# A change to a kernel

A Trainium2 kernel in Tile for eight cores. Each change is traced through the code before it is run; then its result is given, and at the end why.

## The inputs

From the reference program:

~~~python
D_MODEL = 1024
BATCH = 1
SEQ = 1024
DEPTH = 2
CHUNK = 64
EPS = 1e-6
HEAD_DV = 64
RWKV_WIDTH = D_MODEL // 2
RWKV_HEADS = RWKV_WIDTH // HEAD_DV
RWKV_N = HEAD_DV
RWKV_DECAY_LORA = 64
RWKV_AAA_LORA = 64
RWKV_MV_LORA = 32
RWKV_GATE_LORA = 128
RWKV_GN_EPS = 64e-5
GLA_WIDTH = D_MODEL // 4
GLA_HEADS = GLA_WIDTH // HEAD_DV
GLA_DK = HEAD_DV // 2
GLA_GATE_LORA = 16
GLA_GATE_TAU = 16.0
RET_WIDTH = D_MODEL - RWKV_WIDTH - GLA_WIDTH
RET_HEADS = RET_WIDTH // HEAD_DV
RET_DK = HEAD_DV // 2
ROPE_BASE = 10000.0
MIX_WIDTH = RWKV_WIDTH + GLA_WIDTH + RET_WIDTH
IN_SIZES = (RWKV_WIDTH, RWKV_WIDTH, RWKV_WIDTH,
            GLA_HEADS * GLA_DK, GLA_HEADS * GLA_DK, GLA_WIDTH, GLA_WIDTH,
            RET_HEADS * RET_DK, RET_HEADS * RET_DK, RET_WIDTH, RET_WIDTH)
D_IN = sum(IN_SIZES)
D_FF = -(-8 * D_MODEL // (3 * 256)) * 256
kernel_name = 'hymba_rwkv7_gla_retnet_adaln_trunk'
~~~

The reference program's inputs, by name, type and shape, before any split over the cores:

~~~text
x: bfloat16 [1, 1024, 1024]
c: bfloat16 [1, 1024]
ada_w: bfloat16 [2, 1024, 6144]
ada_b: bfloat16 [2, 6144]
norm1_g: bfloat16 [2, 1024]
norm2_g: bfloat16 [2, 1024]
w_in: bfloat16 [2, 1024, 3072]
w_out: bfloat16 [2, 1024, 1024]
rk_mu_rkv: bfloat16 [2, 3, 512]
rk_mu_x: bfloat16 [2, 3, 1024]
rk_w0: bfloat16 [2, 512]
rk_w1: bfloat16 [2, 1024, 64]
rk_w2: bfloat16 [2, 64, 512]
rk_a0: bfloat16 [2, 512]
rk_a1: bfloat16 [2, 1024, 64]
rk_a2: bfloat16 [2, 64, 512]
rk_g1: bfloat16 [2, 1024, 128]
rk_g2: bfloat16 [2, 128, 512]
rk_k_k: bfloat16 [2, 512]
rk_k_a: bfloat16 [2, 512]
rk_r_k: bfloat16 [2, 8, 64]
rk_ln_g: bfloat16 [2, 512]
rk_ln_b: bfloat16 [2, 512]
rk_mu_v: bfloat16 [1, 1024]
rk_v0: bfloat16 [1, 512]
rk_v1: bfloat16 [1, 1024, 32]
rk_v2: bfloat16 [1, 32, 512]
gla_a1: bfloat16 [2, 1024, 16]
gla_a2: bfloat16 [2, 16, 128]
gla_ab: bfloat16 [2, 128]
gla_ln_g: bfloat16 [2, 64]
ffn_w_gate: bfloat16 [2, 1024, 2816]
ffn_w_up: bfloat16 [2, 1024, 2816]
ffn_w_down: bfloat16 [2, 2816, 1024]
norm_f_g: bfloat16 [1024]
~~~

## The kernel

This version passes the check below. Parts that the changes do not touch are left out, as marked.

~~~python
import ml_dtypes
import numpy as np
import concourse.bass as bass
from concourse import mybir
BF = mybir.dt.bfloat16
F32 = mybir.dt.float32
AF = mybir.ActivationFunctionType
OP = mybir.AluOpType
ALL = [list(range(8))]
D, S, T, L = 1024, 1024, 128, 2
EPS = 1e-6
GN_EPS = 64e-5
C0 = 0.6065306597126334
def input_shard_spec():
    return {
        "ada_w": (None, None, ("core_a", "core_b", "hbm")),
        "ada_b": (None, ("core_a", "core_b", "hbm")),
    }
def _consts():
    i = np.arange(128)
    row, col = i[:, None], i[None, :]
    same64 = (row // 64) == (col // 64)
    parts = {}
    parts["ident"] = (row == col)
    parts["mean"] = np.full((128, 128), 1.0 / 1024)
    parts["bsum"] = same64
    parts["cent"] = (row == col) - same64 / 64.0
    parts["bmean"] = same64 / 64.0
    parts["swap"] = (row // 32 == col // 32) & ((row % 32) == ((col % 32) + 16) % 32)
    parts["m2"] = -1.0 * (col < row)
    parts["nu"] = -1.0 * (row < col)
    parts["up"] = row <= col
    parts["zero"] = 0.0 * row * col
    for b in (1, 2, 4, 8, 16, 32):
        parts["o%d" % b] = (row // (2 * b) == col // (2 * b)) & ((row // b) % 2 == (b == 1)) & ((col // b) % 2 == (b != 1))
    parts["gml"] = row <= col
    parts["gmu"] = (row > col) & same64
    parts["hm"] = np.arange(4)[None, :] == (i // 32)[:, None]
    parts["id2"] = (i[:, None] % 64) == np.arange(64)[None, :]
    parts["scan"] = np.ones((128, 128))
    off, arrs, o = {}, [], 0
    for k, v in parts.items():
        v = np.asarray(v, np.float32)
        off[k] = (o, v.shape[1])
        o += v.shape[1]
        arrs.append(v)
    cb = np.concatenate(arrs, axis=1).astype(ml_dtypes.bfloat16)
    lg = np.log1p(-(2.0 ** (-5.0 - np.arange(4, dtype=np.float64))))
    hp = np.repeat(np.arange(4), 32)
    sc = 32.0 ** -0.5
    dm = []
    for h in range(4):
        m, n = row, col
        ex = np.where(same64, np.abs(n - m), n - m)
        dm.append(np.where(same64 | (n > m), np.exp(lg[h] * ex), 0.0) * sc)
    n = np.arange(128)[None, :]
    qdec = np.exp(lg[hp][:, None] * (n + 1)) * sc
    kdec = np.exp(lg[hp][:, None] * (127 - n))
    g128 = np.exp(lg[hp] * 128)[:, None]
    cf = np.concatenate(dm + [qdec, kdec, g128], axis=1).astype(np.float32)
    half = 16
    inv = (10000.0 ** (-np.arange(half, dtype=np.float32) / half)).astype(np.float32)
    ang = np.arange(S, dtype=np.float32)[:, None] * inv[None, :]
    d = np.arange(128) % 32
    cos = np.cos(ang).T[d % 16]
    sin = np.sin(ang).T[d % 16] * np.where(d < 16, -1.0, 1.0)[:, None]
    rope = np.stack([cos, sin], axis=0).astype(np.float32)
    sel = np.zeros((8, 128, 16), np.float32)
    for p in range(8):
        if p > 0:
            sel[p, :, p - 1] = 1.0
            sel[p, :, 8] = 1.0
    return cb, off, cf, rope, sel
class InOrder:
    def __init__(self, tc, eng, dep):
        self.tc, self.eng, self.dep, self.on, self.last = tc, eng, dep, False, None
    def __getattr__(self, name):
        f = getattr(self.eng, name)
        if not callable(f):
            return f
        def call(*a, **k):
            i = f(*a, **k)
            if hasattr(i, "ins"):
                if self.on and self.last is not None:
                    self.tc.add_manual_dep(i.ins, self.last.ins.name, self.dep, reason="program order")
                self.last = i
            return i
        return call
def kernel(tc, ins, outs):
    nc = tc.nc
    NOSYNC = mybir.DependencyInfo(mybir.DependencyClass.NoSync, mybir.DependencyReason.DATA)
    V, A, P, G = InOrder(tc, nc.vector, NOSYNC), InOrder(tc, nc.scalar, NOSYNC), InOrder(tc, nc.tensor, NOSYNC), nc.gpsimd
    cb_np, coff, cf_np, rope_np, sel_np = _consts()
    cb_d = nc.inline_tensor(cb_np, name="c_bf")
    cf_d = nc.inline_tensor(cf_np, name="c_f")
    rope_d = nc.inline_tensor(rope_np, name="c_rope")
    sel_d = nc.inline_tensor(sel_np, name="c_sel")
    pid = nc.sync.partition_id()
    pv_id = nc.vector.partition_id()
    import contextlib
    es = contextlib.ExitStack()
    with es:
        cpool = es.enter_context(tc.tile_pool(name="const", bufs=1))
        wring = es.enter_context(tc.tile_pool(name="wring", bufs=11))
        lpool = es.enter_context(tc.tile_pool(name="lora", bufs=1))
        apool = es.enter_context(tc.tile_pool(name="act", bufs=1))
        wk = es.enter_context(tc.tile_pool(name="wk", bufs=2))
        pp = es.enter_context(tc.tile_pool(name="ps", bufs=7, space=bass.MemoryType.PSUM))
        pk = es.enter_context(tc.tile_pool(name="pk", bufs=1, space=bass.MemoryType.PSUM))
        def psum(dt=F32):
            return pp.tile([128, 512 if dt == F32 else 1024], dt, name="ps", tag="ps")
        share = {
            "xt": "s1", "yr": "s1", "lc": "s1", "vd": "s2", "rn": "s2", "xrow": "s3", "kf": "s4", "lg": "tw", "bg": "ta", "tg": "gep", "orb": "qkb", "s0": "rot", "gall0": "kx", "gall1": "ta", "gs": "kd", "rst": "s4",
            "dh": "s3", "kks": "s3", "ot": "s3", "obf": "rr",
            "bon": "s5", "yb": "s5", "attr": "s1", "ysq": "s6", "attg0": "s6", "osq": "s7", "attg1": "s7", "sg": "sht",
            "rt1": "sht", "rt2": "sht", "pl0": "ob0", "pl1": "ob1", "y0": "kkr", "emr": "tw", "sge": "epr", "sve": "s3", "gcp": "gcpt",
        }
        def work(shape, dt, name, bufs=None):
            tag = share.get(name, name)
            b = 2 if tag in ("ob0", "ob1", "sht") else bufs
            return wk.tile(shape, dt, name=name, tag=tag, bufs=b)
        def bc(ap, n):
            return ap.unsqueeze(2).to_broadcast([ap.shape[0], ap.shape[1], n])
        def bm(ap, n):
            return ap.unsqueeze(1).to_broadcast([ap.shape[0], n, ap.shape[1]])
        def v4(ap):
            return ap.rearrange("p (m t) -> p m t", t=128)
        keep = pk.tile([128, 512], F32, name="keep")
        wz = cpool.tile([128, 512], BF, name="wz")
        V.memset(wz[:], 0.0)
        def warm(ap, n):
            for _ in range(n):
                P.matmul(keep[:, 0:ap.shape[-1]], wz[:, 0:128], ap, start=True, stop=True, skip_group_check=True)
        SETS = {AF.Ln: "natural_log_exp_and_others", AF.Exp: "natural_log_exp_and_others",
                AF.Tanh: "silu_and_others", AF.Silu: "silu_and_others"}
        phase = {"set": None, "load": None, "users": []}
        def act_phase(name, after=()):
            ld = A.preload_act_table_set(name)
            for u in after:
                tc.add_manual_dep(ld.ins, u.ins.name, NOSYNC, reason="table order")
            for u in phase["users"]:
                tc.add_manual_dep(ld.ins, u.ins.name, NOSYNC, reason="table order")
            phase.update(set=name, load=ld, users=[])
        def act(out, in_, func, **kw):
            assert SETS[func] == phase["set"]
            i = A.activation(out, in_, func, **kw)
            tc.add_manual_dep(i.ins, phase["load"].ins.name, NOSYNC, reason="table order")
            phase["users"].append(i)
            return i
        NLE, SIL = "natural_log_exp_and_others", "silu_and_others"
        dmas = []
        depth = [4]
        def wload(out, in_):
            ins_ = nc.sync.dma_start(out=out, in_=in_)
            if len(dmas) >= depth[0]:
                tc.add_manual_dep(
                    ins_.ins, dmas[-depth[0]].ins.name,
                    mybir.DependencyInfo(mybir.DependencyClass.Sync, mybir.DependencyReason.DATA),
                    reason="bound the loads in flight",
                )
            dmas.append(ins_)
            return ins_
        cb = cpool.tile([128, cb_np.shape[1]], BF, name="cb")
        cf = cpool.tile([128, cf_np.shape[1]], F32, name="cf")
        def cc(k, a=0, n=None):
            o, w = coff[k]
            return cb[:, o + a:o + a + (n or w)]
        ident = cc("ident")
        rows = [cpool.tile([128, 128], BF, name="rows%d" % i) for i in range(2)]
        pv = [cpool.tile([128, 128], F32, name="pv%d" % i) for i in range(2)]
        V.memset(rows[0][:], 0.0)
        V.memset(rows[1][:], 0.0)
        xt = work([128, 1024], BF, "xt", 1)
        xrow = work([1, 1024], BF, "xrow", 1)
        rope = cpool.tile([128, 2, 128], F32, name="rope")
        sel = cpool.tile([128, 16], F32, name="sel")
        PR = {}
        fill = [0, 0]
        def addrow(i, eng, name, ap, n):
            eng.dma_start(out=rows[i][fill[i]:fill[i] + n, :], in_=ap[:, :])
            PR[name] = (i, fill[i], n)
            fill[i] += n
        def r128(ap):
            return ap.rearrange("l (a b) -> (l a) b", b=128)
        nc.sync.dma_start(out=cb[:, 0:256], in_=cb_d[:, 0:256])
        addrow(0, nc.scalar, "c", r128(ins["c"]), 8)
        addrow(0, nc.scalar, "adab", r128(ins["ada_b"]), 12)
        addrow(0, nc.scalar, "n1", r128(ins["norm1_g"]), 16)
        addrow(0, nc.scalar, "n2", r128(ins["norm2_g"]), 16)
        addrow(0, nc.scalar, "mux", ins["rk_mu_x"].rearrange("l i (a b) -> (l i a) b", b=128), 48)
        addrow(0, nc.scalar, "mu_v", r128(ins["rk_mu_v"]), 8)
        nc.sync.dma_start(out=xt[:], in_=ins["x"][0, bass.ds(pid * 128, 128), :])
        nc.sync.dma_start(out=xrow[:], in_=ins["x"][0, bass.ds((pid * 128 + 1023) % 1024, 1), :])
        nc.sync.dma_start(out=sel[:], in_=sel_d[bass.ds(pid, 1), :, :].rearrange("o p c -> (o p) c"))
        def late_rows():
            addrow(1, G, "mur", ins["rk_mu_rkv"].rearrange("l i (a b) -> (l i a) b", b=128), 24)
            for nm in ("rk_w0", "rk_a0", "rk_k_k", "rk_k_a", "rk_ln_g", "rk_ln_b"):
                addrow(1, G, nm, r128(ins[nm]), 8)
            addrow(1, G, "rk_r_k", ins["rk_r_k"].rearrange("l (a h) n -> (l a) (h n)", h=2), 8)
            addrow(1, G, "v0", r128(ins["rk_v0"]), 4)
            addrow(1, G, "ab", ins["gla_ab"], 2)
            G.dma_start(out=rows[1][fill[1]:fill[1] + 2, 64:128], in_=ins["gla_ln_g"][:, :])
            G.dma_start(out=rows[1][fill[1]:fill[1] + 2, 0:64], in_=ins["gla_ln_g"][:, :])
            PR["glng"] = (1, fill[1], 2)
            fill[1] += 2
            addrow(1, G, "nf", ins["norm_f_g"].rearrange("(a b) -> a b", b=128), 8)
        def prow(l, name, n=1, a=0):
            i, o, tot = PR[name]
            per = tot // 2 if name not in ("c", "nf", "mu_v", "v0") else 0
            o += per * l + a
            return pv[i][:, o:o + n]
        def load_ada(l):
            tiles = []
            for hf in range(2):
                t = wring.tile([128, 4, 768], BF, name="wr", tag="wr")
                wload(t[:], ins["ada_w"][l, hf * 512:(hf + 1) * 512, :].rearrange("(k p) c -> p k c", p=128))
                tiles.append(t)
            return tiles
        adaw0 = load_ada(0)
        def load_cols(ap, c0, n):
            t = wring.tile([128, 8, n], BF, name="wr", tag="wr")
            v = ap.rearrange("(k p) c -> p k c", p=128)
            h = n // 2
            wload(t[:, :, 0:h], v[:, :, c0:c0 + h])
            wload(t[:, :, h:n], v[:, :, c0 + h:c0 + n])
            return t
        def load_win(l, order):
            return {c: load_cols(ins["w_in"][l], c * 512, 512) for c in order}
        def load_lora(l):
            after = dmas[-1] if dmas else None
            def lload(out, in_):
                if l == 0:
                    return wload(out, in_)
                i = nc.sync.dma_start(out=out, in_=in_)
                tc.add_manual_dep(i.ins, after.ins.name, NOSYNC, reason="behind the loads that are needed first")
            c1 = lpool.tile([128, 8, 304], BF, name="lc1")
            for nm, a, n in (("rk_w1", 0, 64), ("rk_a1", 64, 64), ("rk_g1", 128, 128), ("gla_a1", 288, 16)):
                lload(c1[:, :, a:a + n], ins[nm][l].rearrange("(k p) c -> p k c", p=128))
            wa2 = lpool.tile([128, 512], BF, name="wa2")
            g2 = lpool.tile([128, 512], BF, name="g2")
            vg2 = lpool.tile([128, 512], BF, name="vg2")
# ... lines 242 to 249 left out
        def lora_mu(l, c1):
            cm = apool.tile([128, 8, 288], BF, name="lcm", tag="aup")
            for i, (a, n) in enumerate(((0, 64), (64, 64), (128, 128))):
                G.tensor_mul(cm[:, :, a:a + n], c1[:, :, a:a + n], bc(prow(l, "mux", 8, 8 * i), n))
            if l == 1:
                G.tensor_mul(cm[:, :, 256:288], c1[:, :, 256:288], bc(prow(l, "mu_v", 8), 32))
            return cm
# ... lines 257 to 259 left out
        def columns(i):
            ps = psum(BF)
            P.transpose(ps[:, 0:128], rows[i][:], ident)
            V.tensor_copy(pv[i][:], ps[:, 0:128])
        columns(0)
        cs = work([128, 8], F32, "cs", 1)
        cond = cpool.tile([128, 8], BF, name="cond")
# ... lines 267 to 269 left out
        mod = [cpool.tile([128, 48], F32, name="mod%d" % l) for l in range(L)]
        modm = [cpool.tile([128, 6], F32, name="modm%d" % l) for l in range(L)]
        def gather(dst, src, pat):
            with tc.collective(replica_groups=ALL, shared_outs=[dst], sems=1) as c:
                inc = c.remote_dma_broadcast_einops(dst, src, remote_sem=c.sems[0], repeat=pat)
                c.wait_inc(c.sems[0], inc, acquire=[dst])
        def ada_mm(l, tiles, js=range(6), ps=None):
            ps = ps or psum()
            for j in js:
                for k in range(8):
                    P.matmul(ps[:, j:j + 1], tiles[k // 4][:, k % 4, j * 128:(j + 1) * 128], cond[:, k:k + 1],
                             start=(k == 0), stop=(k == 7), skip_group_check=True)
            if js[-1] < 5:
                return ps
            V.tensor_add(modm[l][:], ps[:, 0:6], prow(l, "adab", 6))
        def ada_gather(l):
            gather(mod[l][:].rearrange("p (r f) -> p r f", r=8), modm[l][:], "R p f -> S p R f")
        lw = load_lora(0)
        nc.sync.dma_start(out=cb[:, 256:], in_=cb_d[:, 256:])
        ada_mm(0, adaw0)
        ada_gather(0)
        win = load_win(0, (1, 0, 2))
        nc.sync.dma_start(out=rope[:], in_=rope_d[:, :, bass.ds(pid * 128, 128)].rearrange("c p t -> p c t"))
        nc.sync.dma_start(out=cf[:], in_=cf_d[:, :])
        win.update(load_win(0, (3, 4, 5)))
        lcm = lora_mu(0, lw[0])
        epsc = cpool.tile([128, 3], F32, name="epsc")
# ... lines 297 to 299 left out
        x = cpool.tile([128, 8, 128], F32, name="x")
        xh = cpool.tile([128, 8], F32, name="xh")
# ... lines 302 to 305 left out
        one = cpool.tile([1, 1], BF, name="one")
# ... lines 307 to 312 left out
        def square(k, n=2):
            sq = sqt[0]
            A.activation(sq[:, k, 1:129], x[:, k, :], AF.Square)
            warm(sq[:, k, 1:129], n)
        sqt = [None]
        def new_sq():
            sqt[0] = apool.tile([128, 8, 129], BF, name="sq", tag="ar")
        def rms():
            sq = sqt[0]
            ps = psum()
            for k in range(8):
                P.matmul(ps[:, 0:128], cc("mean"), sq[:, k, 1:129], start=(k == 0), stop=(k == 7))
            rs = work([128, 129], F32, "rs", 1)
            warm(sq[:, 7, 1:129], 12)
            act(rs[:, 1:129], ps[:, 0:128], AF.Ln, bias=epsc[:, 0:1])
            act(rs[:, 1:129], rs[:, 1:129], AF.Exp, scale=-0.5)
            return rs
        def scales(l, nm, isc):
            s = work([128, 8], F32, "scl", 1)
            V.scalar_tensor_tensor(s[:], mod[l][:, isc * 8:isc * 8 + 8], 1.0, prow(l, nm, 8), OP.add, OP.mult)
            return s
        hlast = [None]
        def norm_to_h(rs, s, sh):
            h = apool.tile([128, 8, 129], BF, name="h", tag="h")
            for k in range(8):
                t = work([128, 128], F32, "xnt", 3)
                V.scalar_tensor_tensor(t[:], x[:, k, :], s[:, k:k + 1], rs[:, 1:129], OP.mult, OP.mult)
                last = A.activation(h[:, k, 1:129], t[:], AF.Identity, bias=sh[:, k:k + 1])
            hlast[0] = last
            return h
        def halo_stat(rs):
            sq = sqt[0]
            V.tensor_mul(sq[:, :, 0], xh[:], xh[:])
            ps = psum()
            for k in range(8):
                P.matmul(ps[:, 0:1], cc("mean"), sq[:, k, 0:1], start=(k == 0), stop=(k == 7))
            act(rs[:, 0:1], ps[:, 0:1], AF.Ln, bias=epsc[:, 0:1])
            act(rs[:, 0:1], rs[:, 0:1], AF.Exp, scale=-0.5)
        def halo_h(h, rs, s, sh):
            t = work([128, 8], F32, "hh", 1)
            V.scalar_tensor_tensor(t[:], xh[:], rs[:, 0:1], s[:], OP.mult, OP.mult)
            V.tensor_add(t[:], t[:], sh)
            V.tensor_scalar(h[:, :, 0], t[:], sel[:, 8:9], None, OP.mult)
# ... lines 356 to 358 left out
        vfirst = cpool.tile([128, 4, 128], BF, name="vfirst")
        for l in range(L):
# ... lines 361 to 371 left out
            def wcol(c, k, n=128):
                t = win[c // 512]
                return t[:, k, c % 512:c % 512 + n]
            def proj(ps, c):
                for k in range(8):
                    P.matmul(ps, wcol(c, k), h[:, k, 1:129], start=(k == 0), stop=(k == 7))
            def kproj(hf):
                ps = psum()
                for m2 in range(2):
                    for k in range(8):
                        P.matmul(ps[:, m2 * 129 + 1:m2 * 129 + 129], wcol(512 + (hf * 2 + m2) * 128, k), h[:, k, 1:129], start=(k == 0), stop=(k == 7), skip_group_check=True)
                return ps
            def shift_mu(i, name):
                mu = prow(l, "mur", 4, 4 * i)
                om = work([128, 4], F32, name + "om", 1)
                V.tensor_scalar(om[:], mu, -1.0, 1.0, OP.mult, OP.add)
                return mu, om
            def shifted(i, name):
                mu, om = shift_mu(i, name)
                out = work([128, 4, 128], F32, name, 1)
                for hf in range(2):
                    ps = psum()
                    for m2 in range(2):
                        m = hf * 2 + m2
                        for k in range(8):
                            P.matmul(ps[:, m2 * 129:m2 * 129 + 129], wcol(i * 512 + m * 128, k), h[:, k, :], start=(k == 0), stop=(k == 7))
                    for m2 in range(2):
                        m = hf * 2 + m2
                        A.activation(out[:, m, :], ps[:, m2 * 129 + 1:m2 * 129 + 129], AF.Copy, scale=om[:, m:m + 1])
                        V.scalar_tensor_tensor(out[:, m, :], ps[:, m2 * 129:m2 * 129 + 128], mu[:, m:m + 1], out[:, m, :], OP.mult, OP.add)
                return out
            def lora1s(ps, a, n, first):
                sl = slice(0, 1) if first else slice(1, 128)
                for k in range(8):
                    P.matmul(ps[:, sl], lcm[:, k, a:a + n], dh[:, k, sl], start=False, stop=(k == 7), skip_group_check=True)
# ... lines 407 to 409 left out
            ps1, ps2, ps3 = psum(), psum(), psum()
            parts = [(ps1[:, 0:128], 0, 128), (ps2[:, 0:128], 128, 128), (ps3[0:48, 0:128], 256, 48) if l == 1 else (ps3[32:48, 0:128], 288, 16)]
            for k in range(8):
                for ps, a, n in parts:
                    P.matmul(ps, c1[:, k, a:a + n], h[:, k, 1:129], start=(k == 0), stop=(k == 7), skip_group_check=True)
            mu, om = shift_mu(1, "kx")
            if l == 1:
                xm = work([128, 8, 8], F32, "xm", 1)
                xmi = V.tensor_mul(xm[:], xla[:], bc(sel[:, 0:8], 8))
                V.tensor_reduce(xh[:], xm[:].rearrange("p r f -> p f r"), mybir.AxisListType.X, OP.add)
                halo_stat(rs)
            else:
                halo_h(h, rs, s1, mod[l][:, 0:8])
            act_phase(SIL)
# ... lines 424 to 427 left out
            def lora2_bias(bias, a=0):
                ps = psum()
                ri, o, _ = PR[bias]
                for m in range(4):
                    P.matmul(ps[:, m * 128:(m + 1) * 128], rows[ri][:], ident[:, o + a + m:o + a + m + 1].to_broadcast([128, 128]), start=m == 0, stop=False, skip_group_check=True)
                return ps
            def lora2(w, p0, p1, src, ps=None):
                first = ps is None
                if first:
                    ps = psum()
                for m in range(4):
                    P.matmul(ps[:, m * 128:(m + 1) * 128], w[p0:p1, m * 128:(m + 1) * 128], src[p0:p1, :], start=first, stop=True, skip_group_check=not first)
                return ps
# ... lines 441 to 454 left out
            pz_ = apool.tile([128, 2, 5, 4, 128], BF, name="pz", tag="exa")
            for g in range(2):
                for i in range(5):
                    mi = G.memset(pz_[:, g, i], 0.0)
                    if l == 1:
                        tc.add_manual_dep(mi.ins, xmi.ins.name, mybir.DependencyInfo(mybir.DependencyClass.Sync, mybir.DependencyReason.DATA),
                                          reason="the halo exchange comes first")
            pz = [[pz_[:, g, i] for i in range(5)] for g in range(2)]
            def sigt(ps, name):
                t = work([128, 4, 128], F32, name, 1)
                act(t[:], v4(ps[:]), AF.Tanh, scale=0.5)
                return t
            ex = apool.tile([128, 512], BF, name="ex", tag="ex")
            ex2 = apool.tile([128, 130], BF, name="ex2", tag="ex2")
            exb = apool.tile([128, 8, 130], BF, name="exb", tag="exb")
            gg = apool.tile([128, 4, 128], BF, name="gg", tag="gg")
            sil = apool.tile([128, 4, 128], BF, name="sil", tag="sil")
            ge = apool.tile([128, 3], F32, name="ge", tag="ge")
            qi = apool.tile([128, 4, 128], BF, name="qi", tag="qi")
            gq4 = [apool.tile([128, 4, 128], BF, name="gq4%d" % u, tag="gq4%d" % u) for u in range(2)]
            st = {}
            def gla_z():
                psz = psum()
                P.matmul(psz[:, 0:128], vg2[32:48, 0:128], l3[32:48, :], start=True, stop=True, tile_position=(32, 0))
                z = work([128, 128], F32, "z", 1)
                na = work([128, 128], F32, "na", 1)
                A.activation(z[:], psz[:, 0:128], AF.Identity, bias=prow(l, "ab"))
                V.scalar_tensor_tensor(na[:], z[:], -1.0, z[:], OP.mult, OP.min)
                act(na[:], na[:], AF.Exp)
                act(na[:], na[:], AF.Ln, bias=1.0)
                V.scalar_tensor_tensor(z[:], z[:], 0.0, na[:], OP.min, OP.subtract)
                st["z"] = z
# ... lines 487 to 517 left out
            def val(gi):
                c = (1792, 2560)[gi]
                ps = psum()
                for k in range(8):
                    P.matmul(ps[:, 0:256], h[:, k, 1:129], wcol(c, k, 256), start=(k == 0), stop=(k == 7))
                t = apool.tile([128, 256], BF, name="vt%d" % gi, tag="vt%d" % gi)
                A.copy(t[:], ps[:, 0:256])
                st["vt%d" % gi] = t
            def ret_qk():
                psq = psum()
                proj(psq[:, 0:128], 2304)
                proj(psq[:, 128:256], 2432)
                qk = work([128, 256], BF, "qkb", 1)
                A.copy(qk[:], psq[:, 0:256])
                t1 = work([128, 2, 128], F32, "rt1", 1)
                V.tensor_mul(t1[:], psq[:, 0:256].rearrange("p (a t) -> p a t", a=2), bm(rope[:, 0, :], 2))
                st["qk"], st["t1"] = qk, t1
# ... lines 535 to 548 left out
            def gla_kv():
                pst = psum(BF)
                P.transpose(pst[:, 0:128], st["gk"][:, 0, :], ident)
                gkt = work([128, 128], BF, "gkt", 1)
                A.copy(gkt[:], pst[:, 0:128])
                psk = psum()
                P.matmul(psk[:, 0:256], gkt[:], st["vt0"][:], start=True, stop=True)
                for hh in range(4):
                    sl = slice(32 * hh, 32 * hh + 32)
                    A.activation(ex2[sl, 0:64], psk[sl, 64 * hh:64 * hh + 64], AF.Copy, scale=ge[sl, 2:3])
                G.tensor_copy(ex2[:, 128:129], ge[:, 1:2])
                G.memset(ex2[:, 129:130], 0.0)
            def ret_kv():
                pst = psum(BF)
                P.transpose(pst[:, 0:128], st["kd"][:], ident)
                kdt = work([128, 128], BF, "kdt", 1)
                A.copy(kdt[:], pst[:, 0:128])
                psk = psum()
                P.matmul(psk[:, 0:256], kdt[:], st["vt1"][:], start=True, stop=True)
                for hh in range(4):
                    sl = slice(32 * hh, 32 * hh + 32)
                    A.copy(ex2[sl, 64:128], psk[sl, 64 * hh:64 * hh + 64])
                gather(exb[:], ex2[:], "R p f -> S p R f")
            def gla_att():
                att = []
                for u, mk in ((0, "gml"), (1, "gmu")):
                    psa_ = psum()
                    P.matmul(psa_[:], st["gk"][:, u, :], gq4[u][:].rearrange("p h t -> p (h t)"), start=True, stop=True)
                    t = work([128, 4, 128], BF, "attg%d" % u, 1)
                    V.tensor_mul(t[:], v4(psa_[:]), bm(cc(mk), 4))
                    att.append(t)
                st["att"] = att
            def ret_att():
                psr = psum()
                P.matmul(psr[:], st["rot"][:, 1, :], st["q4"][:].rearrange("p h t -> p (h t)"), start=True, stop=True)
                attr = work([128, 512], BF, "attr", 1)
                V.tensor_mul(attr[:], psr[:], cf[:, 0:512])
                st["attr"] = attr
            def o_local():
                pso = psum()
                P.matmul(pso[:], cc("zero"), cb[:, 0:512], start=True, stop=True, skip_group_check=True)
                for hh in range(4):
                    po, c0 = 64 * (hh % 2), (hh // 2) * 128
                    for u in range(2):
                        P.matmul(pso[po:po + 64, c0:c0 + 128], st["vt0"][:, 64 * hh:64 * hh + 64], st["att"][u][:, hh, :],
                                 start=False, stop=False, tile_position=(0, po), skip_group_check=True)
                    P.matmul(pso[po:po + 64, 256 + c0:256 + c0 + 128], st["vt1"][:, 64 * hh:64 * hh + 64],
                             st["attr"][:, hh * 128:(hh + 1) * 128], start=False, stop=False, tile_position=(0, po), skip_group_check=True)
                st["pso"] = pso
            def rk_gate():
                psg = lora2(g2, 0, 128, l2)
                A.copy(gg[:].rearrange("p m t -> p (m t)"), psg[:])
            def gates(gi):
                if gi == 0:
                    st["gps"] = psum()
                proj(st["gps"][:, gi * 128:gi * 128 + 128], (2048, 2176, 2816, 2944)[gi])
            def gate_e():
                e = work([128, 512], F32, "sge", 1)
                act(e[:], st["gps"][:], AF.Exp, scale=-1.0)
                st["gcp"] = work([128, 512], BF, "gcp", 1)
                A.copy(st["gcp"][:], st["gps"][:])
                return e
            def gate_sil(e):
                act(e[:], e[:], AF.Ln, bias=1.0)
                act(e[:], e[:], AF.Exp, scale=-1.0)
                return G.tensor_mul(sil[:].rearrange("p m t -> p (m t)"), e[:], st["gcp"][:])
# ... lines 615 to 641 left out
            elt = apool.tile([128, 4], F32, name="elt", tag="elt")
# ... lines 643 to 655 left out
            ar = apool.tile([128, 4, 2, 128], BF, name="ar", tag="ar")
# ... lines 657 to 664 left out
            def sig(out, ps, n, name):
                e = work([128, n], F32, name, 1)
                act(e[:], ps, AF.Exp, scale=-1.0)
                V.tensor_scalar(e[:], e[:], float(2.0 ** 60), None, OP.min)
                act(e[:], e[:], AF.Ln, bias=1.0)
                act(out, e[:], AF.Exp, scale=-1.0)
# ... lines 671 to 685 left out
            aab_ = apool.tile([128, 2, 4, 128], BF, name="aab", tag="aab")
            aup_ = apool.tile([128, 2, 3, 4, 128], BF, name="aup", tag="aup")
# ... lines 688 to 695 left out
            vtok = apool.tile([128, 8, 64], BF, name="vtok", tag="vtok")
            btok = apool.tile([128, 8, 64], BF, name="btok", tag="btok")
            ktok = apool.tile([128, 8, 64], BF, name="ktok", tag="ktok")
            rhs = apool.tile([128, 8, 128], BF, name="rhs", tag="rhs")
            def pair(u, g, mask=True):
                sl = slice(64 * g, 64 * g + 64)
                ps = psum()
                for m in range(4):
                    P.matmul(ps[:, m * 128:(m + 1) * 128], (bet if u == 0 else kap_t)[sl, m, :],
                             ar[sl, m, 0 if u == 2 else 1, :], start=True, stop=True, tile_position=(64 * g, 0))
                if not mask:
                    st["pair%d" % g] = ps
                    return
                dst = aup[g][:, u]
                if u == 2:
                    A.copy(dst, v4(ps[:]))
                    G.tensor_mul(dst, dst, bm(cc("nu"), 4))
                else:
                    V.tensor_mul(dst, v4(ps[:]), bm(cc("up"), 4))
            def tok(kind):
                src = {"v": vb, "b": bet, "k": kap_t, "a": None}[kind]
                pst = psum(BF)
                for m in range(4):
                    P.transpose(pst[:, m * 128:(m + 1) * 128], ar[:, m, 0, :] if kind == "a" else src[:, m, :], ident)
                pv_ = pst[:, 0:512].rearrange("p (h f) -> p h f", f=64)
                if kind == "a":
                    A.activation(rhs[:, :, 0:64], pv_, AF.Copy, scale=-1.0)
                else:
                    A.copy({"v": vtok, "b": btok, "k": ktok}[kind][:], pv_)
            def akv():
                psv = psum()
                for hh in range(8):
                    P.matmul(psv[:, hh * 64:(hh + 1) * 64], aup[hh % 2][:, 2, hh // 2, :], vtok[:, hh, :], start=True, stop=True)
                A.copy(rhs[:, :, 64:128], psv[:].rearrange("p (h f) -> p h f", f=64))
            def bonus():
                bon = work([128, 4, 128], BF, "bon", 1)
                G.tensor_mul(rr[:], rr[:], bc(prow(l, "rk_r_k", 4), 128))
                G.tensor_mul(bon[:], rr[:], kf[:])
                psb = psum()
                P.matmul(psb[:], cc("bsum"), bon[:].rearrange("p m t -> p (m t)"), start=True, stop=True)
                st["psb"] = psb
            def bonus_v():
                psb = st["psb"]
                bf = work([128, 4, 128], F32, "vd", 1)
                V.tensor_mul(bf[:], v4(psb[:]), vv[:])
                st["bf"] = bf
# ... lines 742 to 748 left out
            def run(fs):
                for f in fs:
                    f()
# ... lines 752 to 765 left out
            if l == 0:
                G.tensor_copy(vfirst[:], vv[:])
                vb = vfirst
            else:
                t = work([128, 4, 128], F32, "vd", 1)
                G.tensor_sub(t[:], vfirst[:], vv[:])
# ... lines 772 to 776 left out
            def par(ap, b, odd):
                v = ap.rearrange("p q (c e u) -> p q c e u", e=2, u=b)
                return v[:, :, :, odd, :]
# ... lines 780 to 799 left out
            for g in range(2):
# ... lines 801 to 803 left out
                pt = work([64, 256], BF, "pl%d" % g, 1)
                (A.copy if g else V.tensor_copy)(pt[:], ps[0:64, 0:256])
                ps = psum()
                for q in range(4):
                    P.matmul(ps[0:64, q * 64:(q + 1) * 64], tt[g][0:64, q, 0:64], pt[:, q * 64:(q + 1) * 64], start=True, stop=True, tile_position=(0, 0))
                (A.copy if g else V.tensor_copy)(gt[g][0:64, :, 64:128], ps[0:64, 0:256].rearrange("p (q t) -> p q t", q=4))
            wu = apool.tile([128, 8, 128], BF, name="wu", tag="wu")
            wuv = wu[:].rearrange("p (q g) t -> p g q t", g=2)
            for g in range(2):
                ps = psum()
                for q in range(4):
                    P.matmul(ps[:, q * 128:(q + 1) * 128], gt[g][:, q, :], rhs[:, 2 * q + g, :], start=True, stop=True)
                (A.copy if g else V.tensor_copy)(wuv[:, g], v4(ps[:]))
            depth[0] = 2
            if l == 0:
# ... lines 819 to 822 left out
            def prefix(a, b):
                for j in range(a, b):
                    for u in range(2):
                        V.scalar_tensor_tensor(gall[u][:, j + 1, :], gall[u][:, j, :], cf[:, 768:769] if u else exf[:, j, :], exb[:, j, 64 * u:64 * u + 64], OP.mult, OP.add)
            G.tensor_mul(dg[:], bm(cc("id2"), 4), bc(elt[:, 0:4], 64))
            psM = psum()
            psN = psum()
            P.matmul(psN[:, 0:256], cc("zero"), cb[:, 0:256], start=True, stop=True, skip_group_check=True)
            for hh in range(8):
                p0, m = 64 * (hh % 2), hh // 2
                P.matmul(psM[p0:p0 + 64, m * 64:m * 64 + 64], wu[:, hh, 0:64], btok[:, hh, :], start=True, stop=True, tile_position=(0, p0))
                P.matmul(psN[p0:p0 + 64, m * 64:m * 64 + 64], ktok[:, hh, :], vtok[:, hh, :], start=False, stop=False, tile_position=(0, p0), skip_group_check=True)
                P.matmul(psN[p0:p0 + 64, m * 64:m * 64 + 64], btok[:, hh, :], wu[:, hh, 64:128], start=False, stop=True, tile_position=(0, p0), skip_group_check=True)
            A.copy(ex[:, 256:512], psN[:, 0:256])
            for m in range(4):
                exi = V.scalar_tensor_tensor(ex[:, m * 64:m * 64 + 64], psM[:, m * 64:m * 64 + 64], elt[:, m:m + 1], dg[:, m, :], OP.mult, OP.add)
            exa = apool.tile([128, 8, 512], BF, name="exa", tag="exa")
            gather(exa[:], ex[:], "R p f -> S p R f")
            gs = work([128, 2, 64], BF, "gs", 1)
            exf = work([128, 8, 1], F32, "exf", 1)
            V.tensor_copy(exf[:], exb[:, :, 128:129])
            for u in range(2):
                V.memset(gall[u][:, 0, :], 0.0)
                V.tensor_copy(gall[u][:, 1, :], exb[:, 0, 64 * u:64 * u + 64])
            prefix(1, 7)
            for g in range(2):
                pair(0, g)
            V.tensor_scalar(gs[:, 0:1, :], gall[0][:, bass.ds(pv_id, 1), :], ge[:, 0:1], None, OP.mult)
            V.tensor_copy(gs[:, 1:2, :], gall[1][:, bass.ds(pv_id, 1), :])
            for g in range(2):
                pair(1, g, mask=False)
            for gi in range(4):
                gates(gi)
            ge_ = gate_e()
            o_local()
            rk_gate()
            bonus()
            yf = apool.tile([128, 8, 128], BF, name="yf", tag="rhs")
            qt = apool.tile([128, 4, 128], BF, name="qt", tag="qt")
            lg = work([128, 4, 128], F32, "lg", 1)
            bg = work([128, 4, 128], F32, "bg", 1)
            def carry(j):
                ps = psum()
                for hh in range(8):
                    p0, m = 64 * (hh % 2), hh // 2
                    P.matmul(ps[p0:p0 + 64, m * 64:m * 64 + 64], exa[p0:p0 + 64, j, m * 64:m * 64 + 64],
                             exa[p0:p0 + 64, j - 1, 256 + m * 64:256 + m * 64 + 64], start=True, stop=True, tile_position=(p0, p0))
                return V.tensor_add(exa[:, j, 256:512], ps[:, 0:256], exa[:, j, 256:512])
            first = carry(1)
            V.tensor_scalar(ge_[:], ge_[:], float(2.0 ** 60), None, OP.min)
            V.tensor_mul(aup[0][:, 1], v4(st["pair0"][:]), bm(cc("up"), 4))
            pso = st["pso"]
            for u, qq in ((0, gq4[0]), (1, qi)):
                for hh in range(4):
                    po = 64 * (hh % 2)
                    c0 = u * 256 + (hh // 2) * 128
                    P.matmul(pso[po:po + 64, c0:c0 + 128], gs[:, u, :], qq[:, hh, :], start=False, stop=True, tile_position=(0, po), skip_group_check=True)
            carry(2)
            V.tensor_mul(aup[1][:, 1], v4(st["pair1"][:]), bm(cc("up"), 4))
            orb = work([128, 256], BF, "orb", 1)
            A.copy(orb[:], pso[:, 256:512])
            osq = work([128, 512], BF, "osq", 1)
            A.activation(osq[:, 0:256], pso[:, 0:256], AF.Square)
            sili = gate_sil(ge_)
            psQ = psum()
            P.matmul(psQ[:].rearrange("p (m t) -> p m t", t=128), ident, ar[:, :, 1, :], start=True, stop=True, skip_group_check=True)
            for hh in range(8):
                p0, m, g = 64 * (hh % 2), hh // 2, hh % 2
                P.matmul(psQ[p0:p0 + 64, m * 128:(m + 1) * 128], wu[:, hh, 0:64], aup[g][:, 0, m, :], start=False, stop=True, tile_position=(0, p0), skip_group_check=True)
            for m in range(4):
                A.activation(qt[:, m, :], psQ[:, m * 128:(m + 1) * 128], AF.Copy, scale=elt[:, m:m + 1])
            carry(3)
            bonus_v()
            psr = psum()
            P.matmul(psr[:, 0:256], cc("cent"), orb[:], start=True, stop=True)
            A.activation(osq[:, 256:512], psr[:, 0:256], AF.Square)
            psY = psum()
            P.matmul(psY[:], cc("zero"), cb[:, 0:512], start=True, stop=True, skip_group_check=True)
            for hh in range(4):
                p0, m, g = 64 * (hh % 2), hh // 2, hh % 2
                P.matmul(psY[p0:p0 + 64, m * 128:(m + 1) * 128], vtok[:, hh, :], aup[g][:, 1, m, :], start=False, stop=False, tile_position=(0, p0), skip_group_check=True)
                P.matmul(psY[p0:p0 + 64, m * 128:(m + 1) * 128], wu[:, hh, 64:128], aup[g][:, 0, m, :], start=False, stop=True, tile_position=(0, p0), skip_group_check=True)
            carry(4)
            V.memset(exa[:, 7, 256:512], 0.0)
            for hh in range(4, 8):
                p0, m, g = 64 * (hh % 2), hh // 2, hh % 2
                P.matmul(psY[p0:p0 + 64, m * 128:(m + 1) * 128], vtok[:, hh, :], aup[g][:, 1, m, :], start=False, stop=False, tile_position=(0, p0), skip_group_check=True)
                P.matmul(psY[p0:p0 + 64, m * 128:(m + 1) * 128], wu[:, hh, 64:128], aup[g][:, 0, m, :], start=False, stop=True, tile_position=(0, p0), skip_group_check=True)
            y0 = work([128, 512], F32, "y0", 1)
            A.copy(y0[:], psY[:])
            carry(5)
            psg = psum()
            P.matmul(psg[:], cc("bmean"), osq[:], start=True, stop=True)
            rst = work([128, 512], F32, "rst", 1)
            act(rst[:], psg[:], AF.Ln, bias=epsc[:, 0:1])
            act(rst[:], rst[:], AF.Exp, scale=-0.5)
            carry(6)
            for i in (
                sili,
                G.tensor_mul(lg[:], gg[:], bc(prow(l, "rk_ln_g", 4), 128)),
                G.tensor_add(bg[:], st["bf"][:], bc(prow(l, "rk_ln_b", 4), 128)),
                G.tensor_mul(bg[:], bg[:], gg[:]),
            ):
                tc.add_manual_dep(i.ins, first.ins.name, NOSYNC, reason="behind the wait for the states")
            s0 = work([128, 256], BF, "s0", 1)
            V.tensor_copy(s0[:].unsqueeze(1), exa[:, bass.ds((pv_id + 7) % 8, 1), 256:512])
            psS = psum()
            for hh in range(8):
                p0, m = 64 * (hh % 2), hh // 2
                P.matmul(psS[p0:p0 + 64, m * 128:(m + 1) * 128], s0[p0:p0 + 64, m * 64:m * 64 + 64],
                         qt[p0:p0 + 64, m, :], start=True, stop=True, tile_position=(p0, p0))
            yb = work([128, 512], BF, "yb", 1)
            V.tensor_add(yb[:], psS[:], y0[:])
            V.tensor_mul(rst[:, 0:256], rst[:, 0:256], pso[:, 0:256])
            V.scalar_tensor_tensor(yf[:, 4:6, :].rearrange("p m t -> p (m t)"), rst[:, 0:256], prow(l, "glng"), sil[:, 0:2, :].rearrange("p m t -> p (m t)"), OP.mult, OP.mult)
            psc = psum()
            P.matmul(psc[:], cc("cent"), yb[:], start=True, stop=True)
            V.tensor_mul(rst[:, 256:512], rst[:, 256:512], psr[:, 0:256])
            V.tensor_mul(yf[:, 6:8, :].rearrange("p m t -> p (m t)"), rst[:, 256:512], sil[:, 2:4, :].rearrange("p m t -> p (m t)"))
            ysq = work([128, 512], BF, "ysq", 1)
            A.activation(ysq[:], psc[:], AF.Square)
            psv = psum()
            P.matmul(psv[:], cc("bmean"), ysq[:], start=True, stop=True)
            V.tensor_mul(lg[:], lg[:], v4(psc[:]))
            yr = work([128, 4, 128], F32, "yr", 1)
            yrf = yr[:].rearrange("p m t -> p (m t)")
            act(yrf, psv[:], AF.Ln, bias=epsc[:, 1:2])
            act(yrf, yrf, AF.Exp, scale=-0.5)
            for hf in range(2):
                sl = slice(2 * hf, 2 * hf + 2)
                V.tensor_mul(yr[:, sl, :], yr[:, sl, :], lg[:, sl, :])
                V.tensor_add(yf[:, sl, :], yr[:, sl, :], bg[:, sl, :])
            new_sq()
            pw = [psum() for _ in range(4)]
            for ks in ((4, 5, 6, 7), (0, 1, 2, 3)):
                for m in (0, 2, 4, 6, 1, 3, 5, 7) if ks[0] == 0 else range(8):
                    for k in ks:
                        P.matmul(pw[m // 2][:, (m % 2) * 128:(m % 2) * 128 + 128], wo[m // 4][:, k, (m % 4) * 128:(m % 4) * 128 + 128], yf[:, k, :], start=(k == 4 and m % 2 == 0), stop=(k == 3), skip_group_check=True)
                    if k == 3:
                        V.scalar_tensor_tensor(x[:, m, :], pw[m // 2][:, (m % 2) * 128:(m % 2) * 128 + 128], mod[l][:, 16 + m:17 + m], x[:, m, :], OP.mult, OP.add)
                        square(m, 0)
            rs = rms()
            if l == 0:
                ada_mm(1, adaw1)
            P.on = V.on = False
            s2 = scales(l, "n2", 4)
            h2 = norm_to_h(rs, s2, mod[l][:, 24:32])
            act_phase(SIL, [hlast[0]])
            if l == 0:
                ada_gather(1)
            ac = apool.tile([128, 22, 128], BF, name="actt", tag="exa")
            wg = ins["ffn_w_gate"][l].rearrange("(k p) c -> p k c", p=128)
            wu_ = ins["ffn_w_up"][l].rearrange("(k p) c -> p k c", p=128)
            for j2 in range(11):
                t = wring.tile([128, 2, 8, 256], BF, name="wr", tag="wr")
                depth[0] = 2 if j2 < 5 else 4
                ld = wload(t[:, 0], wg[:, :, j2 * 256:(j2 + 1) * 256])
                if j2 == 5:
                    tc.add_manual_dep(ld.ins, exi.ins.name, mybir.DependencyInfo(mybir.DependencyClass.Sync, mybir.DependencyReason.DATA),
                                      reason="the exchange of the states goes first")
                wload(t[:, 1], wu_[:, :, j2 * 256:(j2 + 1) * 256])
                ps = psum()
                for q in range(4):
                    gu, jj = q // 2, q % 2
                    for k in range(8):
                        P.matmul(ps[:, q * 128:(q + 1) * 128], t[:, gu, k, jj * 128:(jj + 1) * 128], h2[:, k, 1:129], start=(k == 0), stop=(k == 7))
                sg = work([128, 256], F32, "sg", 2)
                act(sg[:], ps[:, 0:256], AF.Silu)
                if l == 0 and j2 == 5:
                    lw = load_lora(1)
                    lcm = lora_mu(1, lw[0])
                V.tensor_mul(ac[:, 2 * j2:2 * j2 + 2, :].rearrange("p j t -> p (j t)"), sg[:], ps[:, 256:512])
            act_phase(NLE)
            wd = ins["ffn_w_down"][l].rearrange("(j p) c -> p j c", p=128)
            new_sq()
            pd = [psum() for _ in range(4)]
            for jc in range(6):
                nj = min(4, 22 - 4 * jc)
                t = wring.tile([128, 4, 1024], BF, name="wr", tag="wr")
                for q in range(0, nj, 2):
                    wload(t[:, q:q + 2, :], wd[:, 4 * jc + q:4 * jc + q + 2, :])
                for m in (0, 2, 4, 6, 1, 3, 5, 7) if jc == 5 else range(8):
                    for q in range(nj):
                        j = 4 * jc + q
                        P.matmul(pd[m // 2][:, (m % 2) * 128:(m % 2) * 128 + 128], t[:, q, m * 128:(m + 1) * 128], ac[:, j, :], start=(j == 0 and m % 2 == 0), stop=(j == 21), skip_group_check=True)
                    if jc == 5:
                        V.scalar_tensor_tensor(x[:, m, :], pd[m // 2][:, (m % 2) * 128:(m % 2) * 128 + 128], mod[l][:, 40 + m:41 + m], x[:, m, :], OP.mult, OP.add)
                        square(m)
            if l == 0:
                depth[0] = 2
                xl = work([128, 8], F32, "xl", 1)
                V.tensor_copy(xl[:], x[:, :, 127])
                xla = work([128, 8, 8], F32, "xla", 1)
                gather(xla[:], xl[:], "R p f -> S p R f")
                win = load_win(1, (1, 0, 2, 3, 4, 5))
        rs = rms()
        nf = prow(1, "nf", 8)
        ob = work([128, 8, 128], BF, "obf", 1)
        ot = work([128, 1024], BF, "ot", 1)
        oall = []
        for hf in range(2):
            ps = psum(BF)
            for k in range(4 * hf, 4 * hf + 4):
                V.scalar_tensor_tensor(ob[:, k, :], x[:, k, :], nf[:, k:k + 1], rs[:, 1:129], OP.mult, OP.mult)
                P.transpose(ps[:, (k % 4) * 128:(k % 4 + 1) * 128], ob[:, k, :], ident)
            A.copy(ot[:, hf * 512:(hf + 1) * 512], ps[:, 0:512])
            oall.append(wring.tile([128, 8, 512], BF, name="oall%d" % hf, tag="wr"))
        with tc.collective(replica_groups=ALL, shared_outs=[oall[0][:], oall[1][:]], sems=2) as c:
            incs = [c.remote_dma_broadcast_einops(oall[hf][:], ot[:, hf * 512:(hf + 1) * 512], remote_sem=c.sems[hf], repeat="R p f -> S p R f") for hf in range(2)]
            for hf in range(2):
                c.wait_inc(c.sems[hf], incs[hf], acquire=[oall[hf][:]])
        for hf in range(2):
            nc.sync.dma_start(out=outs[0][0, :, hf * 512:(hf + 1) * 512].rearrange("(r p) f -> p r f", p=128), in_=oall[hf][:])
~~~

## The check

Each version is built for the chip and then run in the instruction-level simulator with its race detector on. The run must end, and the outputs must be finite and agree with the reference within bounds. A version can fail by a data race, a semaphore race, a deadlock, NaN or inf, wrong values, a read of memory that it has not written, or a refusal by the build. The simulator fills memory that was never written with NaN and refuses most reads of bytes that still belong to an earlier tile. Tile gives a tile its slot at its first write; tiles of one tag take their slots in the order in which the code first writes them, while other ready work may be reordered; a deadlock over slots is found when the kernel is built.

## Change 1, to the kernel above

~~~diff
--- before.py
+++ after.py
@@ -2,6 +2,8 @@
 import numpy as np
 import concourse.bass as bass
 from concourse import mybir
+from concourse.kernels.custom_comms.operand import get_peer_info
+from concourse.libnrt import ArmIdentity
 BF = mybir.dt.bfloat16
 F32 = mybir.dt.float32
 AF = mybir.ActivationFunctionType
@@ -16,6 +18,10 @@
         "ada_w": (None, None, ("core_a", "core_b", "hbm")),
         "ada_b": (None, ("core_a", "core_b", "hbm")),
     }
+def _first_of_chip(n):
+    arms = [ArmIdentity(k, n=n) for k in range(n)]
+    at = {(a.node_id_4, a.logical): a.pa for a in arms}
+    return {int(a): (a.logical % 8, at[a.node_id_4, a.logical - a.logical % 8]) for a in arms}, at
 def _consts():
     i = np.arange(128)
     row, col = i[:, None], i[None, :]
@@ -1027,9 +1033,21 @@
                 P.transpose(ps[:, (k % 4) * 128:(k % 4 + 1) * 128], ob[:, k, :], ident)
             A.copy(ot[:, hf * 512:(hf + 1) * 512], ps[:, 0:512])
             oall.append(wring.tile([128, 8, 512], BF, name="oall%d" % hf, tag="wr"))
+        homes, at = _first_of_chip(128)
         with tc.collective(replica_groups=ALL, shared_outs=[oall[0][:], oall[1][:]], sems=2) as c:
-            incs = [c.remote_dma_broadcast_einops(oall[hf][:], ot[:, hf * 512:(hf + 1) * 512], remote_sem=c.sems[hf], repeat="R p f -> S p R f") for hf in range(2)]
-            for hf in range(2):
-                c.wait_inc(c.sems[hf], incs[hf], acquire=[oall[hf][:]])
+            for arm in tc.SwitchCoreId([mybir.EngineType.Pool], n=128):
+                rank, home = homes[int(arm)]
+                if rank:
+                    to = get_peer_info(arm.pa, home)
+                    for hf in range(2):
+                        c.remote_dma(oall[hf][:, rank, :], ot[:, hf * 512:(hf + 1) * 512], remote_sem=c.sems[hf],
+                                     pid=to.peer_pid, routing_id=to.peer_routing_id, dma_engine_mask=to.peer_dma_mask)
+                else:
+                    c.wait_entry_barrier(synchronizes=[oall[0][:], oall[1][:]])
+                    base = arm.logical
+                    inc = sum(bin(get_peer_info(at[arm.node_id_4, base + q], home).peer_dma_mask).count("1") for q in range(1, 8))
+                    for hf in range(2):
+                        c.wait_inc(c.sems[hf], inc, acquire=[oall[hf][:]])
+        nc.sync.dma_start(out=outs[0][0, 0:128, :], in_=ot[:])
         for hf in range(2):
-            nc.sync.dma_start(out=outs[0][0, :, hf * 512:(hf + 1) * 512].rearrange("(r p) f -> p r f", p=128), in_=oall[hf][:])
+            nc.sync.dma_start(out=outs[0][0, 128:1024, hf * 512:(hf + 1) * 512].rearrange("(r p) f -> p r f", p=128), in_=oall[hf][:, 1:8, :])
~~~

### Trace

1. The hunks, in order.
 - Imports: `get_peer_info` and `ArmIdentity` are added.
 - `_first_of_chip(n)`: builds a map from each of `n` core identities to `(rank on its chip, address of the chip's first core)`, plus a lookup `at`.
 - Final exchange: two `remote_dma_broadcast_einops` and two unconditional `wait_inc` become a switch on the core id on the Pool engine. It touches `oall[0]`, `oall[1]` (tag `wr`, [128, 8, 512] BF16), `ot` ([128, 1024] BF16, tag `s3`), and `c.sems[0]`, `c.sems[1]`.
 - Output: a new `nc.sync.dma_start` writes rows 0:128 from `ot`. The two old stores shrink to rows 128:1024, read from `oall[hf][:, 1:8, :]`.

2. The identity map. For logical 0, `a.logical % 8` is 0 and home is its own `pa`. For logical 5, rank is 5 and home is `at[node, 0]`. For logical 127, rank is 7 and home is `at[node, 120]`. Does the receiver rebuild the same pairs? It uses `at[arm.node_id_4, base + q]` for q 1 to 7 with `base = arm.logical`, a multiple of 8, against the same `home`. Sender q uses `get_peer_info(arm.pa, home)`. The arguments are equal, so the masks are equal. Whether `at` covers each `(node_id_4, logical)` key rests on library code that does not appear; nothing printed contradicts it.

3. Shapes of the sends. `oall[hf][:, rank, :]` is [128, 512]; `ot[:, hf * 512:(hf + 1) * 512]` is [128, 512]: hf 0 covers columns 0:512, hf 1 covers 512:1024. Both are BF16 in SBUF, and the partitions come from dim 0. The seven senders write blocks 1 to 7 of the first core, each 512 × 2 = 1024 bytes per partition, without overlap. The destinations are legal.

4. Semaphore counts. Can a wait on the first core be met too early? It waits for `inc`, the sum of the popcounts of seven masks, once on `c.sems[0]` and once on `c.sems[1]`. Each sender makes one `remote_dma` per `hf` on the matching semaphore. If each participating engine posts one increment, the total is reached only when all seven have landed; the Trainium skill's DMA page describes such per-engine completion increments, with an intermediate value proving nothing about which bytes landed. The two halves use separate semaphores, so they do not fill one another's count. The exact increment of `remote_dma` is not printed; the sum is consistent with the mask passed as `dma_engine_mask`.

5. Removed waits. Before, every core ran `c.wait_inc(c.sems[hf], incs[hf], acquire=[oall[hf][:]])` for both halves. After, only the `else` arm, rank 0, has them. Ranks 1 to 7 execute two sends and nothing that receives. Is the receiver's slot free before a send lands? Rank 0 has `c.wait_entry_barrier(synchronizes=[oall[0][:], oall[1][:]])`, and the collective names both as `shared_outs`; the handshake for senders is inside the collective, whose code does not appear. A fault there cannot be read off these lines.

6. The source `ot`. It is written by `A.copy(ot[:, hf * 512:(hf + 1) * 512], ps[:, 0:512])` for hf 0 and 1 before the sends. The new store reads all 1024 columns, [128, 1024], into `outs[0][0, 0:128, :]`, matching in shape. Both the sends and the store only read `ot`, and no later tile takes tag `s3`. This closes.

7. Rank 0's reads. Block 0 of each `oall` is not written on rank 0. Does a store read it? The slice is `[:, 1:8, :]`, seven blocks, with destination rows 128:1024 as seven groups of 128. Blocks 1 to 7 come from ranks 1 to 7, so on rank 0 every byte read has a writer, and the waits acquire the tiles. On that core block 0 is replaced by `ot`, which is its own rows 0:128. Rank 0 gives the complete output.

8. Ranks 1 to 7's reads. The stores stand outside the switch:
 `nc.sync.dma_start(out=outs[0][0, 128:1024, hf * 512:(hf + 1) * 512]..., in_=oall[hf][:, 1:8, :])`.
 Every core issues them. Who writes `oall[0][:, 1:8, :]` in core 3's own SBUF? The broadcast did so before. Now each send goes to `home`, the first core. Core 3's send writes core 0's block 3; cores 1, 2, 4 to 7 also write core 0. Nothing targets core 3, and there is no memset or local copy into `oall`. So all seven blocks, 7 × 1024 bytes per partition per half, have no writer under this name on core 3; the same holds on cores 1 to 7.

9. What lies in those bytes? `oall` is taken from `wring` with tag `wr`, `bufs=11`, after two layers of loads. Per layer the ring serves the `w_in` tiles, eleven FFN gate/up tiles and six down tiles, so slots are reused many times; the `oall` slots were filled by earlier weight tiles. The content is therefore an earlier tile's data, finite weights, not zeros. Tile's tracking sees `shared_outs` as a write at build time, so the build can accept the read; only at run time on ranks 1 to 7 is the write absent. The check states that most reads of bytes still belonging to an earlier tile are refused.

10. Could this be harmless because only core 0's output counts? The design suggests that intention: ranks 1 to 7 also place their own `ot`, rows 128r onward, at rows 0:128. Even so, the stale read itself occurs on those cores and is refused if ownership is followed per core. If it were tolerated and every core's output compared, values would be wrong: core 3 would put its rows 384:512 at 0:128. If only core 0 were compared and the ownership test satisfied by the collective's bookkeeping, it would pass.

11. Deadlock. Rank 0's waits depend on seven sends that need only `ot` and the readiness handshake; ranks 1 to 7 wait for no data from rank 0. No cycle appears in the printed lines. The load-time sections left out (`load_lora`, `pair` and others) are unaffected.

12. Weighing. The counts, shapes and rank 0's data hold. The certain fault on every schedule is the store on ranks 1 to 7 that reads `oall[hf][:, 1:8, :]`, which nothing writes there since the receive was removed. It is met before any comparison of values, so a refused read of another tile's bytes ranks above wrong values. The forecast is G, with the chance of a pass resting on stale reads off the first core going unnoticed.

Verdict before the run: it reads memory that it has not written, or goes out of bounds (chance of passing: 30 in 100).

### Result

The version read memory that it had not written, or went out of bounds.

~~~text
concourse.bass_interp.WorkerFailure: Worker process crashed during simulation: 4 (exit code 1)
Worker 4 raised RuntimeError: Attempt to read data for sbuf tensor oall0_4448 (id: 367) accessed memory that's potentially conflicting with
- wr_3986 (line 983, id: 347)
~~~

## Why change 1 failed

Another version passed the same check. Against the failing version:

~~~diff
--- before.py
+++ after.py
@@ -1035,7 +1035,7 @@
             oall.append(wring.tile([128, 8, 512], BF, name="oall%d" % hf, tag="wr"))
         homes, at = _first_of_chip(128)
         with tc.collective(replica_groups=ALL, shared_outs=[oall[0][:], oall[1][:]], sems=2) as c:
-            for arm in tc.SwitchCoreId([mybir.EngineType.Pool], n=128):
+            for arm in tc.SwitchCoreId([mybir.EngineType.Pool, mybir.EngineType.SP], n=128):
                 rank, home = homes[int(arm)]
                 if rank:
                     to = get_peer_info(arm.pa, home)
@@ -1048,6 +1048,6 @@
                     inc = sum(bin(get_peer_info(at[arm.node_id_4, base + q], home).peer_dma_mask).count("1") for q in range(1, 8))
                     for hf in range(2):
                         c.wait_inc(c.sems[hf], inc, acquire=[oall[hf][:]])
-        nc.sync.dma_start(out=outs[0][0, 0:128, :], in_=ot[:])
-        for hf in range(2):
-            nc.sync.dma_start(out=outs[0][0, 128:1024, hf * 512:(hf + 1) * 512].rearrange("(r p) f -> p r f", p=128), in_=oall[hf][:, 1:8, :])
+                    nc.sync.dma_start(out=outs[0][0, 0:128, :], in_=ot[:])
+                    for hf in range(2):
+                        nc.sync.dma_start(out=outs[0][0, 128:1024, hf * 512:(hf + 1) * 512].rearrange("(r p) f -> p r f", p=128), in_=oall[hf][:, 1:8, :])
~~~

The stores stand after the switch, so every core issues `in_=oall[hf][:, 1:8, :]`. Only rank 0 has a writer for those blocks: each sender's `c.remote_dma(oall[hf][:, rank, :], ...)` goes to `home`, the chip's first core. On worker 4 no send lands. The announced count does not hold the store there, because at the join an arm that announced less is padded up to the largest total, so the read proceeds. `oall0` was taken from the `wring` ring under tag `wr`; its bytes on worker 4 still belong to an earlier `wr` tile, which the message names as `wr_3986`.

The rule comes from the message and the check: most reads of bytes still belonging to an earlier tile are refused, the read of `oall0` here among them. The repair moves all three stores into the `else` arm, and `mybir.EngineType.SP` is added so that the arm can carry `nc.sync` work. This is a cure: ranks 1 to 7 no longer read `oall`, and on rank 0 the waits acquire it. In the passing kernel the broadcast pushed every block to every core.

On a chip, ranks 1 to 7 would store stale `wr` bytes to rows 128:1024. Whether that harms the result depends on where `outs` lives per core, which nothing printed settles (not run).

The trace in hindsight. The forecast was right. Step 8 decided it, and step 9 named the stale `wr` tiles that the message confirms. No step that bears on the fault is false; step 11's aside is wrong to list `pair` among the sections left out, since its body is printed in full, and of `load_lora` only a part is left out. Recounted: 512 × 2 = 1024 bytes per block and partition, seven blocks per half, core 3's rows 384:512. Two statements were guesses: step 9's that the build accepts the read, and step 4's increment per engine. The first is settled by the simulation having started; the second is supported by the passing version, which keeps the same `inc`. Step 10's doubt is settled too: ownership is followed per core, and the passing version stores from rank 0 alone. Step 5's handshake and step 2's lookup rested on unprinted code, and both ran in the passing version. Step 11's absence of a deadlock agrees with the run reaching a read.

To carry over. When a broadcast to all cores becomes sends to one core, check every later read of the destination tile on the cores that no longer receive, including reads placed after the per-core switch.
